# A change to a kernel

A Trainium2 kernel in raw Bass. Each change is traced through the code before it is run; then its result is given, and at the end why.

## The inputs

From the reference program:

~~~python
D_MODEL = 1024
BATCH = 1
SEQ = 512
DEPTH = 1
EPS = 1e-6
POOL_WINDOWS = (2, 4, 8, 16)
POOL_GROUPS = 4
POOL_WIDTH = D_MODEL // 2
POOL_GROUP_DIM = POOL_WIDTH // POOL_GROUPS
DN_HEADS = 8
DN_HEAD_DIM = 128
DN_WIDTH = DN_HEADS * DN_HEAD_DIM
CONV_WIDTH = 4
CHUNK = 64
PEER_HEADS = 8
N_KEYS = 128
N_EXPERTS = N_KEYS * N_KEYS
PEER_TOPK = 16
PEER_HALF = 128
PEER_QUERY_DIM = 2 * PEER_HALF
PEER_BLOCK = 64
SPLIT_POINTS = (
    POOL_WIDTH,
    POOL_WIDTH + 3 * DN_WIDTH,
    POOL_WIDTH + 4 * DN_WIDTH,
    POOL_WIDTH + 4 * DN_WIDTH + DN_HEADS,
    POOL_WIDTH + 4 * DN_WIDTH + 2 * DN_HEADS,
    POOL_WIDTH + 4 * DN_WIDTH + 2 * DN_HEADS + D_MODEL,
)
IN_COLS = POOL_WIDTH + 4 * DN_WIDTH + 2 * DN_HEADS + 2 * D_MODEL
HEAD_DIM = 64
NSA_HEADS = 8
NSA_KV_HEADS = 2
SWA_HEADS = 8
SWA_KV_HEADS = 2
CMP_BLOCK = 32
CMP_STRIDE = 16
CMP_HIDDEN = 256
SLC_BLOCK = 64
N_SELECT = 16
NSA_WINDOW = 512
SWA_WINDOW = 128
Q_BLOCK = 128
RMS_EPS = 1e-6
NEG = -1e30
def setup_inputs(seed=0):
    out = dict(first_inputs(seed))
    for name, value in second_inputs(seed + 1).items():
        if name != "x":
            out[name + "_2"] = value
    return out
def setup_inputs(seed=0):
    import zlib
    import numpy as np
    out = dict(_drawn_inputs(seed))
    spreads = {}
    factors = {'b_ada_2': 4.03, 'g_post_2': 2.67, 'pe_cmp_k_2': 64.0, 'pe_cmp_v_2': 8.0}
    for name, (base, spread) in spreads.items():
        noise = np.random.default_rng([zlib.crc32(name.encode()), seed]).standard_normal(out[name].shape)
        drawn = base * np.exp(spread * noise) if base else spread * noise
        out[name] = __import__('jax').numpy.asarray(drawn.astype(out[name].dtype))
    for name, factor in factors.items():
        out[name] = (out[name] * factor).astype(out[name].dtype)
    return out
~~~

## The kernel

This version passes the check below. Parts that the changes do not touch are left out, as marked.

~~~python
import numpy as np
import concourse.bass as bass
from concourse import mybir
from contextlib import ExitStack
D = 1024
S = 512
P = 128
KT = D // P
TT = S // P
HEADS = 8
HD = 128
TOPK = 16
RING = 8
EPS = 1e-6
EXPERTS_A = 128
# ... lines 16 to 40 left out
STREAM = {}
# ... lines 42 to 45 left out
    STREAM[_n] = _at
# ... lines 47 to 53 left out
def program(nc, x_in, stream, params_in, consts_in, keys_in, out):
# ... lines 55 to 58 left out
    hidden_dram = nc.dram_tensor("hidden", [EXPERTS_A, P, S], f32).ap()
    gate_dram = nc.dram_tensor("gate_matrix", [CD, P, EXPERTS_A, BLOCK_T], f32).ap()
    with ExitStack() as ctx:
# ... lines 62 to 70 left out
        ring = sb("ring", RING * 1024)[:, :].rearrange("p (s n) -> p s n", s=RING)
        RS = sb("rstd", S)
        small = sb("small", 1024)
        work_at = -(-nc.sbuf_base // 32) * 32
        work = sb("work", 31600)
        ps = ctx.enter_context(nc.psum_tensor("ps", [P, 8, 512], f32))
# ... lines 77 to 97 left out
        XT = view(acts, 0, KT, S)
        XN = view(acts, KT * S, KT, S)
# ... lines 100 to 107 left out
        w_mix, w_ffn, w_final, w_mid, w_sum, w_post = (sm.take(KT) for x in range(6))
# ... lines 109 to 138 left out
        PICK_AT = r2.at
        keys = r2.take(16, P)
        SC, SC2, CAND2 = r2.take(2, TT, P), r2.take(TT, P), r2.take(TT, 128)
        V1, I1 = r2.take(TT, 16, TOPK), r2.take(TT, 16, TOPK)
        BITS = r2.take(4, 512)
        assert r2.at == PICK_AT + 8192
        PICK = [nc.alloc_sbuf_tensor_at(f"pick_{z}", [P, TOPK * 512], mybir.dt.bfloat16, offset=work_at + 4 * (PICK_AT + 4096 * z))[:, :]
                .rearrange("p (j n) -> p j n", j=TOPK) for z in range(2)]
        CAND, I1F = r2.take(TT, 128), r2.take(TT, 16, TOPK)
        CAND_FLAT = CAND.rearrange("p c n -> p (c n)")
        TOP, POS, PF = r2.take(TT, 8, TOPK), r2.take(TT, 8, TOPK), r2.take(2, TT, 8, TOPK)
        GSUM = r2.take(TT, 8)
        IDENT_H = nc.alloc_sbuf_tensor_at("ident_half", [P, P], mybir.dt.bfloat16, offset=work_at + 4 * r2.at)[:, :]
# ... lines 152 to 155 left out
        def split_at(name, base, at, *dims):
            t = nc.alloc_sbuf_tensor_at(name, [P, int(np.prod(dims))], mybir.dt.float32r, offset=base + 4 * at)
            return view(t, 0, *dims)
        XH, XL = split_at("x_hi", work_at, 0, KT, S), split_at("x_lo", work_at, 4096, KT, S)
        DH, RING_LO = split_at("down_hi", work_at, 28672, 2, 1024), split_at("ring_lo", ring_at, 0, RING, 1024)
# ... lines 161 to 166 stand in the diff
        GG = view(work, 24576, 2, CD, GROUP, BLOCK_T)
        ROW, YTOK = view(work, 0, ROWS, 1024), view(work, ROWS * 1024, 1024)
        HID_L, W_L = view(work, ROWS * 1024 + 1024, P), view(work, ROWS * 1024 + 1024 + P, P)
# ... lines 170 to 176 left out
        X_LO = split_at("xn_lo", acts_at, KT * S, KT, S)
        W_NEXT1 = split_at("w_hi_1_next", work_at, 20 * S, 1024)
        X_HI1, W_HI1 = split_at("xn_hi_1", acts_at, 0, KT, S), split_at("w_hi_1", work_at, IN_HI, 2, 1024)
        BA_HI, BA_LO = split_at("ba_hi", work_at, IN_HI + 2048, KT * 16), split_at("ba_lo", work_at, IN_HI + 2176, KT * 16)
# ... lines 181 to 185 left out
        W_NEXT2 = split_at("w_hi_2_next", work_at, r5.at + KT * S + 2048, 1024)
# ... lines 187 to 198 left out
        w_loaded = [sem(f"w_loaded_{s}") for s in range(RING)]
        tile_done = sem("tile_done")
        bank_free = [sem(f"bank_free_{b}") for b in range(4)]
# ... lines 202 to 205 left out
        norm_sq, norm_acc, norm_sum, norm_part = sem("norm_sq"), sem("norm_acc"), sem("norm_sum"), sem("norm_part")
# ... lines 207 to 229 left out
        sc_done, sc_ready, topk_done, cand_ready = (sem(n) for n in (
            "sc_done", "sc_ready", "topk_done", "cand_ready"))
        cand_used, picked, ident_half = sem("cand_used"), sem("picked"), sem("ident_half_ready")
# ... lines 233 to 242 left out
        x_hi, x_lo, prod_done = (sem(n) for n in ("x_hi", "x_lo", "prod_done"))
# ... lines 244 to 252 left out
        tile_hi, tile_lo, ba_hi, ba_lo = sem("tile_hi"), sem("tile_lo"), sem("ba_hi"), sem("ba_lo")
# ... lines 254 to 282 left out
        DOWN0, UP0 = STREAM["experts"], STREAM["experts"] + EXPERTS_A
        def up_bank(d):
            return 7 - d
        def fill_seq(f):
            return STREAM["fill_0"] if f == 0 else STREAM["fill_1"] if f == 1 else STREAM["fill_2"] + f - 2
        def in2_seq(t):
            return STREAM["w_in_2"] + t if t < 25 else fill_seq(t - 25)
        def filled_in(u, places):
            return [4 + (3 * u + p) // KT for p in places if (3 * u + p) % KT == KT - 1]
        def nth(base, later):
# ... lines 293 to 301 stand in the diff
        X_IN, X_DELTA, X_MERGED, X_IN2, X_ATTN, X_MERGED2 = range(6)
        block = ctx.enter_context(nc.Block())
        @block.sync
        def _(sp):
            sp.wait_ge(x_part[3], 16)
            for s in range(RING):
                sp.dma_start(ring[:, s, :], stream[s, :, :]).then_inc(w_loaded[s], 16)
                if s == 2:
                    sp.dma_start(consts[:, 2 * P:], consts_in[:, 2 * P:]).then_inc(consts_loaded, 16)
            e0 = STREAM["experts"]
            na, nd = STREAM["ada"], STREAM["dn_up"]
            for a, b, at in ((RING, na, RING), (na, nd, na + 32), (nd, e0, na), (e0, e0 + RING, e0)):
                with sp.Fori(0, (b - a) // RING) as i:
                    for s in range(RING):
                        sp.wait_ge(tile_done, i * RING + (a - RING + s + 1))
                        sp.dma_start(ring[:, s, :], stream[ds(i * RING + (at + s), 1), :, :]
                                     .rearrange("o p n -> p (o n)")).then_inc(w_loaded[s], 16)
# ... lines 319 to 328 left out
            with sp.Fori(0, 15) as p:
                for s in range(RING):
                    sp.wait_ge(tile_done, p * RING + (DOWN0 + s + 1))
                    sp.dma_start(ring[:, s, :], stream[ds(p * 16 + (e0 + 16 + s - (4 if s < 4 else 0)), 1), :, :]
                                 .rearrange("o p n -> p (o n)")).then_inc(w_loaded[s], 16)
                    store_hidden(s, p)
            for s in range(RING):
                sp.wait_ge(tile_done, DOWN0 + 120 + s + 1)
                sp.dma_start(ring[:, s, :], stream[e0 + 8 + s + (0 if s < 4 else 4), :, :]).then_inc(w_loaded[s], 16)
# ... lines 338 to 345 left out
            with sp.Fori(0, 14) as p:
                for s in range(RING):
                    sp.wait_ge(tile_done, p * RING + (UP0 + s + 1))
                    sp.dma_start(ring[:, s, :], stream[ds(p * 16 + (e0 + 24 + s + (0 if s < 4 else 4)), 1), :, :]
                                 .rearrange("o p n -> p (o n)")).then_inc(w_loaded[s], 16)
# ... lines 351 to 353 left out
            for s in range(RING):
                sp.wait_ge(tile_done, UP0 + 112 + s + 1)
                sp.dma_start(ring[:, s, :], stream[e0 + 248 + s, :, :]).then_inc(w_loaded[s], 16)
# ... lines 357 to 366 left out
            for n in range(STREAM["w_in_2"], N_STREAM):
# ... lines 368 to 375 left out
                sp.dma_start(ring[:, n % RING, :], stream[dram_of(n), :, :]).then_inc(w_loaded[n % RING], 16)
# ... lines 377 to 380 left out
            for k in range(KT):
# ... lines 382 to 385 left out
                sp.dma_start(out[:, k * S:(k + 1) * S], XT[:, k, :]).then_inc(out_written, 16)
            sp.wait_ge(out_written, 16 * KT)
        @block.gpsimd
        def _(pool):
# ... lines 390 to 398 left out
            for g in range(4):
                pool.wait_ge(bank_free[g], 1)
# ... lines 401 to 452 left out
            for d in range(KT):
                pool.wait_ge(bank_free[d % 4], (60 + d) // 4 + 1)
                g_.tensor_tensor(XN[:, d, :], GT[:, d, :], GT[:, 8 + d, :], ALU.add).then_inc(merged, 1)
            add_squares(SQ1, norm_sq, SQ_FFN, norm_acc)
# ... lines 457 to 463 stand in the diff
                g_.tensor_tensor(CAND[:, :, 64:112].rearrange("p c (a b) -> p c a b", a=12),
                                 over(a[:, :, 4:16], 3, 4), over(b[:, :, 0:4], 2, 12), ALU.add).then_inc(cand_ready, 1)
            with pool.Fori(0, ND // 16) as j:
# ... lines 467 to 499 left out
            for m in range(108, 113):
                pool.wait_ge(bank_free[m % 4], m // 4 + 1)
# ... lines 502 to 516 left out
            for d in range(KT):
                pool.wait_ge(bank_free[(121 + d) % 4], (121 + d) // 4 + 1)
                g_.tensor_tensor(XN[:, d, :], GT2[:, d, :], GT2[:, 8 + d, :], ALU.add).then_inc(merged, 1)
            add_squares(SQ1, norm_sq, SQ_POST, norm_acc)
            pool.wait_ge(final_part, KT)
            for k in range(1, KT, 2):
                pool.wait_ge(post_mul, k + 1)
                g_.tensor_tensor(XT[:, k, :], XT[:, k, :], ZZ[:, k, :], ALU.add).then_inc(out_odd, 1)
            pool.wait_ge(dup_done, 64)
        @block.scalar
        def _(act):
# ... lines 528 to 534 left out
            def tile_high(n0, t, dst, i=None, own=None):
                n, later = n0 + t, 0 if i is None else i
                act.wait_ge(w_loaded[n % RING], later * 16 + 16 * (n // RING + 1))
                if t >= 2 and own is None:
                    act.wait_ge(tile_done, later * 8 + (n - 1))
                nc.scalar.activation(dst[:, t % 2, :] if own is None else own, ring[:, n % RING, :], ACT.Copy)\
                    .then_inc(tile_hi, 1)
            def x_high(k, src, dst):
                nc.scalar.activation(dst[:, k, :], src[:, k, :], ACT.Copy).then_inc(xn_hi, 1)
# ... lines 544 to 597 left out
            for u in range(16):
# ... lines 599 to 601 left out
                take(36 + u, GT[:, u, :], ACT.Sigmoid).then_inc(bank_free[u % 4], 1)
# ... lines 603 to 623 left out
            for r in range(HEADS // 2):
# ... lines 625 to 639 left out
                def ktok(p, h, s, b):
                    act.wait_ge(dT[p].sem, dT[p].done(r, "turn"))
                    nc.scalar.activation(four(s.kt), ps[:, b, :], ACT.Copy).then_inc(dA[p].sem, 1)
# ... lines 643 to 649 left out
                def lts(p, h, s, b):
                    act.wait_ge(dT[p].sem, dT[p].done(r, "lt"))
                    nc.scalar.activation(four(s.df), ps[:, b + 2, :], ACT.Copy).then_inc(dA[p].sem, 1)
# ... lines 653 to 658 left out
                for l in range(1, LEVELS):
                    def x(p, h, s, b):
                        act.wait_ge(dT[p].sem, dT[p].done(r, f"x{l}"))
                        nc.scalar.activation(four(s.x), ps[:, b, :], ACT.Copy).then_inc(dA[p].sem, 1)
                    each(x)
                for c in range(TT):
                    def vn(p, h, s, b):
                        act.wait_ge(dT[p].sem, dT[p].done(r, f"v{c}"))
                        nc.scalar.activation(s.vn, ps[:, b + 1, 0:P], ACT.Copy).then_inc(dA[p].sem, 1)
# ... lines 668 to 684 left out
            act.dma_start(view(acts, 0, KT * S), x_in).then_inc(x_loaded, 16)
            act.wait_ge(tile_done, nd)
            for p0 in ADA_PART:
# ... lines 688 to 693 stand in the diff
                    tile_high(nd, t + 2, W_HID)
                if t == KT - 1:
                    tile_high(nd, t + 3, W_HID, None, W_NEXTD)
                if t < KT:
                    act.wait_ge(merged, t + 1)
                    x_high(t, XN, M_HI1)
                else:
# ... lines 701 to 706 stand in the diff
                act.wait_ge(norm_part, KT + k + 1)
# ... lines 708 to 715 stand in the diff
                    act.wait_ge(tile_done, STREAM["query"] + hz + 1)
# ... lines 717 to 722 stand in the diff
                    if q >= 2:
# ... lines 724 to 731 stand in the diff
            def gelu(a, i=None, stride=16):
                act.wait_ge(tile_done, nth((DOWN0 + a + 1, stride), i))
                if a >= 2:
                    act.wait_ge(hidden_stored[a % 2], nth((16 * (a // 2), 8 * stride), i))
                nc.scalar.activation(GE[:, a % 2, :], ps[:, a % 2, :], ACT.Gelu).then_inc(gelu_done, 1)
            def high_up(b, i=None):
                act.wait_ge(w_loaded[b % RING], nth((16 * ((UP0 + b) // RING + 1), 16), i))
                if b >= 4:
                    act.wait_ge(tile_done, nth((UP0 + b - 3, 8), i))
                nc.scalar.activation(UH[:, b % 4, :], ring[:, b % RING, :], ACT.Copy).then_inc(up_hi, 1)
# ... lines 742 to 764 stand in the diff
                            nc.scalar.activation(GB[:, par, :, t:t + 4],
                                                 ps[:, 4 + t // 4 % 4, :].rearrange("p (t i) -> p i t", t=4), ACT.Copy)\
                                .then_inc(gate_out, 1)
# ... lines 768 to 775 stand in the diff
                act.wait_ge(gate_written[par], 16 * (CD // 2) + 16)
            for a in range(120, 128):
                if a + 2 < EXPERTS_A:
                    high_down(a + 2)
                gelu(a)
# ... lines 781 to 786 left out
            with act.Fori(0, 14) as i:
# ... lines 788 to 793 left out
            n0 = STREAM["w_in_2"]
            nc.scalar.activation(zero_exp[:, 3:4], eps_norm, ACT.Sqrt)
            act.wait_ge(weights_ready, 2)
            for d in range(KT):
                act.wait_ge(acc_done, 8 + d + 1)
                nc.scalar.activation(XN[:, d, :], XT[:, d, :], ACT.Square, scale=w_sum[:, d:d + 1]).then_inc(norm_sq, 1)
# ... lines 800 to 805 left out
            for k in range(KT):
                act.wait_ge(norm_part, 2 * KT + k + 1)
                nc.scalar.activation(X_HI2[:, k, :], XN[:, k, :], ACT.Identity, bias=mod[:, k:k + 1]).then_inc(xn_hi, 1)
            def fill_high(t):
                n, prev = in2_seq(t), in2_seq(t - 2)
                act.wait_ge(w_loaded[n % RING], 16 * (n // RING + 1))
                act.wait_ge(tile_done, prev + 1)
                nc.scalar.activation(W_HI2[:, t % 2, :], ring[:, n % RING, :], ACT.Copy).then_inc(tile_hi, 1)
            for u in range(21):
# ... lines 815 to 822 left out
                take(92 + u, dst, ACT.Silu if 8 <= u < 16 else ACT.Copy).then_inc(bank_free[u % 4], 1)
            for t in range(23, 27):
                fill_high(t)
            def fill_take(f):
# ... lines 827 to 829 left out
                nc.scalar.activation(FG[:, f % 2, :], ps[:, 3, :], ACT.Copy).then_inc(fill_free, 1)
                if f + 2 < 16:
                    fill_high(25 + f + 2)
            act.wait_ge(tile_done, STREAM["v_tok"] + 4)
# ... lines 834 to 837 left out
            for kv in range(2):
                act.wait_ge(tile_done, STREAM["cmp_k1" if kv == 0 else "cmp_v1"] + 4)
# ... lines 840 to 925 left out
        def _(dve):
# ... lines 927 to 937 left out
            def scaled(k, src, dst, weight, bank=SUM_BANK):
                return v.scalar_tensor_tensor(dst[:, k, :], src[:, k, :], weight[:, k:k + 1], ps[:, bank, :],
                                              ALU.mult, ALU.mult)
# ... lines 941 to 1019 left out
            for r in range(HEADS // 2):
# ... lines 1021 to 1059 left out
                def level0(p, h, s, b):
                    dve.wait_ge(dA[p].sem, dA[p].done(r, "lts"))
                    link(v.tensor_tensor(s.tt, s.df, over(const("block")[:, 0:P], 1, TT), ALU.mult))
                    v.tensor_tensor(s.tt, over(ident, 1, TT), s.tt, ALU.subtract).then_inc(dV[p].sem, 1)
# ... lines 1064 to 1119 left out
            for d in range(KT):
                dve.wait_ge(tile_done, nd + d + 1)
                v.tensor_tensor(GT[:, 8 + d, :], GT[:, 8 + d, :], ps[:, d % 4, :], ALU.mult)\
                    .then_inc(bank_free[d % 4], 1)
# ... lines 1124 to 1127 left out
                x_low(X_MERGED, d, XN, M_HI1, X_LO)
# ... lines 1129 to 1131 left out
            last.then_inc(ada_read, 1)
            dve.wait_ge(ada_read, 1)
            link(v.scalar_tensor_tensor(g_eff, mod[:, 8:16], 1.0, param("g_pre"), ALU.add, ALU.mult))
# ... lines 1135 to 1190 stand in the diff
            flat = posu.rearrange("p c h k -> p (c h k)")
            bits = [BITS[:, x, :].bitcast(u32) for x in range(4)]
            for dst, op, n in zip(bits, (ALU.logical_shift_right,) * 2 + (ALU.bitwise_and,) * 2, (4, 2, 12, 3)):
# ... lines 1194 to 1196 left out
            link(v.scalar_tensor_tensor(first, bits[1], 12.0, bits[0], ALU.subtract, ALU.max))
            link(v.scalar_tensor_tensor(second, first, 4.0, bits[2], ALU.is_lt, ALU.mult))
            link(v.tensor_tensor(second, second, bits[3], ALU.add))
            dve.wait_ge(sc_done, 16)
# ... lines 1201 to 1207 stand in the diff
                for j in range(TOPK):
# ... lines 1209 to 1222 stand in the diff
            link(last)
            v.tensor_copy(TILE_Q, SEL_L[:, 0, :])
            v.tensor_scalar(LOOK_T, SEL_L[:, 0, :], float(EXPERTS_A - GROUP), -float(GROUP), ALU.is_ge, ALU.mult)
            link(v.tensor_tensor(TILE_L, ident, iota, ALU.mult))
            link(v.tensor_reduce(COL_L, TILE_L, AX.X, ALU.add))
            link(v.tensor_scalar(TILE_Q, TILE_Q, 2, None, ALU.logical_shift_right))
            link(v.tensor_tensor(LOOK_T, LOOK_T, SEL_L[:, 0, :], ALU.add))
# ... lines 1230 to 1240 stand in the diff
                for x in range(16):
                    for u in (0, 4):
                        t, slot = 8 * x + u, 8 * (x % 2) + u
                        dve.wait_ge(token_mm, i * 128 + (t + 4))
# ... lines 1245 to 1253 stand in the diff
                if b % GROUP == 0:
                    dve.wait_ge(hidden_loaded[g % 2], nth((16 * (g // 2 + 1), 16), i))
                    dve.wait_ge(gate_loaded[g % 2], nth((16 * (g // 2 + 1), 16), i))
                h = HD_IN[:, g % 2, b % GROUP, :].rearrange("p (c t) -> p c t", t=BLOCK_T)
                v.tensor_tensor(h, h, GG[:, g % 2, :, b % GROUP, :], ALU.mult).then_inc(prod_done, 1)
            def low_up(b, i=None):
                dve.wait_ge(up_hi, nth((b + 1, 8), i))
                v.tensor_tensor(UL[:, b % 4, :], ring[:, b % RING, :], UH[:, b % 4, :].bitcast(f32), ALU.subtract)\
                    .then_inc(up_lo, 1)
            def low_act(b, i=None):
                dve.wait_ge(w_hi, nth((b + 1, 8), i))
                v.tensor_tensor(WL[:, b % 4, :], HD_IN[:, b // GROUP % 2, b % GROUP, :], WH[:, b % 4, :].bitcast(f32),
                                ALU.subtract).then_inc(w_done, 1)
# ... lines 1267 to 1300 left out
            for d in range(KT):
                dve.wait_ge(y_done, d + 1)
                v.tensor_tensor(XT[:, d, :], XT[:, d, :], ps[:, up_bank(d), :], ALU.add).then_inc(acc_done, 1)
# ... lines 1304 to 1317 left out
            for k in range(KT + 1):
                if k < KT:
                    scaled(k, XT, XN, w_mid).then_inc(norm_part, 1)
                if k:
                    dve.wait_ge(xn_hi, 8 * X_IN2 + k)
                    v.scalar_tensor_tensor(X_LO[:, k - 1, :], XN[:, k - 1, :], mod[:, k - 1:k],
                                           X_HI2[:, k - 1, :].bitcast(f32), ALU.add, ALU.subtract).then_inc(xn_lo, 1)
            def fill_low(t):
                n = in2_seq(t)
                dve.wait_ge(tile_hi, SPLIT_BEFORE[n0] + t + 1)
                v.tensor_tensor(RING_LO[:, n % RING, :], ring[:, n % RING, :], W_HI2[:, t % 2, :].bitcast(f32),
                                ALU.subtract).then_inc(tile_lo, 1)
            for t in range(3, 25):
# ... lines 1331 to 1333 left out
                if 7 <= t < 7 + KT:
                    dve.wait_ge(norm_bc, SUM_FINAL)
                    scaled(t - 7, XT, XT, w_final, FINAL_BANK).then_inc(final_part, 1)
# ... lines 1337 to 1451 left out
        def _(pe):
            def mm(o, lhsT, rhs, start=True, stop=True):
                return nc.tensor.matmul(o, lhsT, rhs, start=start, stop=stop, skip_group_check=True)
            def weights(n):
                pe.wait_ge(w_loaded[n % RING], 16 * (n // RING + 1))
                return ring[:, n % RING, :]
            def project(n, m, x):
                w = weights(n)
                pe.wait_ge(bank_free[m % 4], m // 4)
                for k in range(KT):
                    last = mm(ps[:, m % 4, :], w[:, k * P:(k + 1) * P], x[:, k, :], k == 0, k == KT - 1)
                last.then_inc(tile_done, 1)
            def three(o, wh, wl, xh, xl, first, last):
                mm(o, wh, xh, first, False)
                mm(o, wh, xl, False, False)
                return mm(o, wl, xh, False, last)
            def project_split(n0, t, m, j, wh, x, i=None, odd=0, own=None):
# ... lines 1469 to 1472 left out
                for k in range(KT):
                    if i is None:
                        pe.wait_ge(xn_lo, 8 * j + k + 1)
                    ks = slice(k * P, (k + 1) * P)
# ... lines 1477 to 1487 left out
            def project_half_split(n0, t, m, k0):
                s = (n0 + t) % RING
                pe.wait_ge(tile_lo, SPLIT_BEFORE[n0] + t + 1)
                for o in range(2):
                    pe.wait_ge(bank_free[(m + o) % 4], (m + o) // 4)
                    for k in range(4):
                        pe.wait_ge(xn_lo, 8 * X_ATTN + k0 + k + 1)
                        ks = slice(o * 512 + k * P, o * 512 + (k + 1) * P)
# ... lines 1496 to 1498 left out
            def project_pair(n0, t, m, j, hi, x, order=range(KT), odd=0):
                for k in order:
                    pe.wait_ge(xn_lo, 8 * j + k + 1)
                    ks = slice(k * P, (k + 1) * P)
# ... lines 1503 to 1543 left out
            for c in range(TT):
                cs = slice(c * P, (c + 1) * P)
                for k in range(KT):
                    ks = slice(k * 16, (k + 1) * 16)
# ... lines 1548 to 1566 left out
            for r in range(HEADS // 2):
# ... lines 1568 to 1575 left out
                def spread(p, h, s, b):
                    pe.wait_ge(dV[p].sem, dV[p].done(r, "rd"))
                    mm(ps[:, b, :], ones, s.sq[:, 0, :])
                    mm(ps[:, b + 1, :], ones, s.sq[:, 1, :]).then_inc(dT[p].sem, 1)
# ... lines 1580 to 1595 left out
                def decay(p, h, s, b):
                    pe.wait_ge(dV[p].sem, dV[p].done(r, "gu"))
                    pe.wait_ge(dA[p].sem, dA[p].done(r, "ktok"))
                    mm(ps[:, b, :], ones, s.gu.rearrange("p c t -> p (c t)")).then_inc(dT[p].sem, 1)
# ... lines 1600 to 1629 left out
                for c in range(TT):
                    def pq(p, h, s, b):
                        pe.wait_ge(dV[p].sem, dV[p].done(r, f"o{c - 1}"))
                        mm(ps[:, b, 0:P], QKV[:, 8 + h, c * P:(c + 1) * P], s.state)
                        mm(ps[:, b, P:2 * P], QKV[:, h, c * P:(c + 1) * P], s.state).then_inc(dT[p].sem, 1)
                    def vnew(p, h, s, b):
                        pe.wait_ge(dV[p].sem, dV[p].done(r, f"r{c}" if c else f"u{LEVELS - 1}"))
                        mm(ps[:, b + 1, 0:P], s.tt[:, c, :], s.r if c else s.vb[:, 0, :]).then_inc(dT[p].sem, 1)
# ... lines 1638 to 1651 left out
            project_pair(STREAM["dn_up"], 0, 60, X_DELTA, W_HID, (Z_HI, Z_LO))
            for u in range(2, 8):
                if u == 3:
                    pe.wait_ge(ada_rows, 1)
                project_split(STREAM["dn_up"], u, 60 + u, X_DELTA, W_HID, (Z_HI, Z_LO), own=W_NEXTD if u == 2 else None)
            for t in range(24):
                p0 = ADA_PART[t // 8]
                last = mm(ps[:, ADA_BANK[t // 8], t:t + 1], ADA_ROWS[p0:p0 + 1, (t % 8) * P:(t % 8 + 1) * P], ones[p0:p0 + 1, 0:1])
            last.then_inc(ada_turned, 1)
            project_pair(STREAM["dn_up"], 8, 68, X_MERGED, W_HID, (M_HI1, X_LO))
            for u in range(10, 16):
                project_split(STREAM["dn_up"], u, 60 + u, X_MERGED, W_HID, (M_HI1, X_LO), own=W_NEXTD if u == 10 else None)
            sum_squares(SQ1, norm_acc, 2, norm_sq, SQ_FFN)
            spread_rstd(SUM_FFN)
# ... lines 1666 to 1682 stand in the diff
                    pe.wait_ge(sc_ready, q - 3)
                for c in range(TT):
                    last = mm(ps[:, 4 + q % 4, c * P:(c + 1) * P], QP[:, q % 4, c * P:(c + 1) * P], keys[:, q, :])
                last.then_inc(sc_done, 1)
            for b in range(2):
                pe.wait_ge(bank_free[b], 23)
            def hidden(a, i=None, stride=16):
                pe.wait_ge(down_lo, nth((a + 1, stride), i))
                if a >= 2:
                    pe.wait_ge(gelu_done, nth((a - 1, stride), i))
                for k in range(KT):
                    ks = slice(k * P, (k + 1) * P)
                    last = three(ps[:, a % 2, :], DH[:, a % 2, ks], RING_LO[:, a % RING, ks], XH[:, k, :], XL[:, k, :],
                                 k == 0, k == KT - 1)
                last.then_inc(tile_done, 1)
            def gate_tokens(x, i):
                for u in range(8):
                    t, slot = 8 * x + u, 8 * (x % 2) + u
                    if u % 4 == 0:
                        pe.wait_ge(gate_out, i * 32 + (t // 4 + 1))
                        pe.wait_ge(gated_a, i * 32 + (t // 4 + 1))
# ... lines 1704 to 1711 stand in the diff
            for z, bank in ((0, 4), (1, 5)):
                for j in range(TOPK):
                    pe.wait_ge(picked, z * TOPK + j + 1)
                    for c in range(TD):
# ... lines 1716 to 1735 stand in the diff
            def expert_part(b, d):
                dd = slice(d * P, (d + 1) * P)
                return three(ps[:, up_bank(d), 0:ND], UH[:, b % 4, dd], UL[:, b % 4, dd], WH[:, b % 4, :], WL[:, b % 4, :],
                             b == 0, b == EXPERTS_A - 1)
            def expert_ready(b, i=None):
                pe.wait_ge(up_lo, nth((b + 1, 8), i))
                pe.wait_ge(w_done, nth((b + 1, 8), i))
# ... lines 1743 to 1752 left out
            with pe.Fori(0, 14) as i:
# ... lines 1754 to 1780 left out
            def fill(n):
                for x in range(filled[0], filled[0] + n):
                    f, k = divmod(x, KT)
                    t, s = 25 + f, fill_seq(f) % RING
                    if k == 0:
                        pe.wait_ge(tile_lo, SPLIT_BEFORE[n0] + t + 1)
                        if f:
                            pe.wait_ge(fill_free, f)
                        else:
                            pe.wait_ge(bank_free[3], 28)
                    ks = slice(k * P, (k + 1) * P)
# ... lines 1792 to 1797 left out
            for j in range(4):
                t, n = 21 + j, STREAM["v_tok"] + j
                pe.wait_ge(tile_lo, SPLIT_BEFORE[n0] + t + 1)
                for c in range(TT):
                    cs = slice(c * P, (c + 1) * P)
# ... lines 1803 to 1821 left out
            for b in range(4):
                pe.wait_ge(bank_free[b], (113 - b + 3) // 4)
# ... lines 1824 to 1995 left out
~~~

## The check

Each version is built for the chip and then run in the instruction-level simulator with its race detector on. The run must end, and the outputs must be finite and agree with the reference within bounds. A version can fail by a data race, a semaphore race, a deadlock, NaN or inf, wrong values, a read of memory that it has not written, or a refusal by the build. The simulator fills memory that was never written with NaN and refuses most reads of bytes that still belong to an earlier tile. The race detector takes semaphore waits and drains, with what follows from them, as order. Queue order serves between TensorE's matmuls and transposes, except in the row-tile case below; on another engine it does not order a compute instruction's write after an earlier compute instruction's read, whatever the distance. It also counts as data races, when nothing orders them, two engines on one PSUM bank and 32-partition quadrant, reads included; two matmuls from different row tiles of one tiling mode into one bank and quadrant; and two Pool instructions in which different Q7 cores both read or both write the same 16 partitions, the cores being counted from each operand's start partition. A wait on an engine's compute instruction covers its earlier compute instructions. Most reads of SBUF or PSUM bytes last written under another tensor's name are refused, padding included.

## Change 1, to the kernel above

~~~diff
--- before.py
+++ after.py
@@ -161,6 +161,7 @@
         r3 = Region(work, 8192)
         ONE_A, ONE_B = r3.take(16, P), r3.take(16, P)
         GB = r3.take(2, EXPERTS_A, BLOCK_T)
+        W_NEXTQ = split_at("w_hi_q_next", work_at, PICK_AT + 6144, 1024)
         UH, UL = split_at("up_hi", work_at, 8192, 4, 1024), split_at("up_lo", work_at, 12288, 4, 1024)
         WH, WL = split_at("act_hi", work_at, 16384, 4, ND), split_at("act_lo", work_at, 16384 + 4 * ND, 4, ND)
         HD_IN = view(work, 20480, 2, GROUP, ND)
@@ -293,9 +294,13 @@
             return base[0] if later is None else later * base[1] + base[0]
         def pair_side(v, level, side):
             return v.rearrange("p (a s n) -> p a s n", s=2, n=2 ** level)[:, :, side, :]
-        IN_TILES, DN_TILES, IN2_TILES, OUT_TILES = 52, 16, 41, 16
-        SPLIT_BEFORE = {STREAM["w_in"]: 0, STREAM["dn_up"]: IN_TILES, STREAM["w_in_2"]: IN_TILES + DN_TILES,
-                        STREAM["o_nsa"]: IN_TILES + DN_TILES + IN2_TILES}
+        IN_TILES, DN_TILES, Q_TILES, IN2_TILES, OUT_TILES = 52, 16, 16, 41, 16
+        SPLIT_BEFORE = {STREAM["w_in"]: 0, STREAM["dn_up"]: IN_TILES, STREAM["query"]: IN_TILES + DN_TILES,
+                        STREAM["w_in_2"]: IN_TILES + DN_TILES + Q_TILES,
+                        STREAM["o_nsa"]: IN_TILES + DN_TILES + Q_TILES + IN2_TILES}
+        TOKEN_TILE = 24
+        def query_tile(t):
+            return W_NEXTQ if t == 2 else DH[:, t % 2, :]
         SUM_BANK, FINAL_BANK = 7, 6
         SQ_MIX, SQ_FFN, SQ_MID, SQ_POST = (KT * x for x in range(4))
         SUM_MIX, SUM_FFN, SUM_MID, SUM_FINAL, SUM_POST = range(1, 6)
@@ -457,7 +462,7 @@
             for h in range(8):
                 pool.wait_ge(topk_done, 2 * h + 2)
                 if h:
-                    pool.wait_ge(cand_used, h)
+                    pool.wait_ge(cand_used, 2 * h)
                 a, b = V1[:, :, 2 * h, :], V1[:, :, 2 * h + 1, :]
                 g_.tensor_tensor(CAND[:, :, 0:64].rearrange("p c (a b) -> p c a b", a=4),
                                  over(a[:, :, 0:4], 3, 16), over(b, 2, 4), ALU.add)
@@ -688,6 +693,13 @@
                 last = nc.scalar.activation(ADA_ROWS[p0:p0 + 1, :].rearrange("p (b n) -> p b n", b=2),
                                             ps[p0:p0 + 1, 3:8:4, :], ACT.Copy)
             last.then_inc(ada_rows, 1)
+            nq = STREAM["query"]
+            def query_high(t):
+                n = nq + t
+                act.wait_ge(w_loaded[n % RING], 16 * (n // RING + 1))
+                if t >= 3:
+                    act.wait_ge(tile_done, n - 1)
+                nc.scalar.activation(query_tile(t), ring[:, n % RING, :], ACT.Copy).then_inc(tile_hi, 1)
             for t in range(DN_TILES):
                 act.wait_ge(tile_done, nd + t + 1)
                 if t + 2 < DN_TILES and t not in (0, KT):
@@ -701,6 +713,8 @@
                     d = t - KT
                     act.wait_ge(bank_free[d % 4], (68 + d) // 4 + 1)
                     square(d, XT, SQ1, norm_sq)
+                if t in (11, 12, 13):
+                    query_high(t - 11)
             act.dma_start(keys.rearrange("p a b -> p (a b)"), keys_in).then_inc(keys_loaded, 16)
             root(SUM_FFN, SUM_BANK, eps_norm)
             for k in range(KT):
@@ -708,8 +722,7 @@
                 nc.scalar.activation(XH[:, k, :], XN[:, k, :], ACT.Copy).then_inc(x_hi, 1)
             def high_down(a, i=None, stride=16):
                 act.wait_ge(w_loaded[a % RING], nth((16 * ((DOWN0 + a) // RING + 1), 2 * stride), i))
-                if a >= 2:
-                    act.wait_ge(tile_done, nth((DOWN0 + a - 1, stride), i))
+                act.wait_ge(tile_done, nth((DOWN0 + a - 1, stride), i))
                 nc.scalar.activation(DH[:, a % 2, :], ring[:, a % RING, :], ACT.Copy).then_inc(down_hi, 1)
             for hz in range(17):
                 if hz < 16:
@@ -717,6 +730,10 @@
                     if hz >= 4:
                         act.wait_ge(sc_done, hz - 3)
                     take(76 + hz, QP[:, hz % 4, :], ACT.Copy).then_inc(bank_free[hz % 4], 1)
+                    if 1 <= hz < 14:
+                        query_high(hz + 2)
+                    elif hz >= 14:
+                        high_down(hz - 14)
                 if hz:
                     q = hz - 1
                     act.wait_ge(sc_done, q + 1)
@@ -724,8 +741,6 @@
                         act.wait_ge(topk_done, q - 1)
                     nc.scalar.activation(SC[:, q % 2, :, :].rearrange("p c t -> p (c t)"), ps[:, 4 + q % 4, :],
                                          ACT.Copy).then_inc(sc_ready, 1)
-                    if q in (12, 13):
-                        high_down(q - 12)
             nc.scalar.activation(zero_exp[:, 0:1], ea[:, 0:1], ACT.Copy).then_inc(gate_out, 4)
             nc.scalar.activation(zero_exp[:, 1:2], ea[:, 0:1], ACT.Copy).then_inc(gate_written[0], 16)
             nc.scalar.activation(zero_exp[:, 2:3], ea[:, 0:1], ACT.Copy).then_inc(gate_written[1], 16)
@@ -742,23 +757,23 @@
             def high_act(b, i=None):
                 act.wait_ge(prod_done, nth((b + 1, 8), i))
                 nc.scalar.activation(WH[:, b % 4, :], HD_IN[:, b // GROUP % 2, b % GROUP, :], ACT.Copy).then_inc(w_hi, 1)
-            for a in range(16):
+            for a in range(TOKEN_TILE):
                 high_down(a + 2)
                 gelu(a)
-                if a == 3:
+                if a == 12:
                     act.wait_ge(gd_ready, 1)
                     nc.scalar.activation(TOP.rearrange("p c h k -> p (c h k)"), view(CAND_FLAT, 0, 512), ACT.Exp)\
                         .then_inc(ge_ready, 1)
                 for n, dst in enumerate((I1T, I2T, GTT)):
-                    if a == (9, 9, 10)[n]:
+                    if a == (17, 17, 18)[n]:
                         act.wait_ge(turned, n + 1)
                         nc.scalar.activation(dst, ps[:, 4 + n, 0:ND], ACT.Copy).then_inc(turned_read, 1)
             with act.Fori(0, 3) as i:
                 for par in range(2):
                     act.wait_ge(gate_written[par], i * 16 + 16)
                     for x in range(8):
-                        high_down(16 + 8 * par + x + 2, i)
-                        gelu(16 + 8 * par + x, i)
+                        high_down(TOKEN_TILE + 8 * par + x + 2, i)
+                        gelu(TOKEN_TILE + 8 * par + x, i)
                         for u in (0, 4):
                             t = 8 * x + u
                             act.wait_ge(token_mm, i * 128 + (par * 64 + t + 4 + 16))
@@ -768,8 +783,8 @@
                     act.wait_ge(gate_out, i * 32 + (16 * (par + 1) + 4))
                     act.dma_start(gate_dram[ds(i * 2 + par, 1), :, :, :].rearrange("o p i t -> p (o i t)"),
                                   GB[:, par, :, :].rearrange("p i t -> p (i t)")).then_inc(gate_written[par], 16)
-            with act.Fori(0, 7) as i:
-                for a in range(64, 72):
+            with act.Fori(0, 6) as i:
+                for a in range(TOKEN_TILE + 48, TOKEN_TILE + 56):
                     high_down(a + 2, i, 8)
                     gelu(a, i, 8)
             for par in range(2):
@@ -1135,56 +1150,70 @@
             v.tensor_tensor(w_mid, w_final, g_eff, ALU.mult)
             v.scalar_tensor_tensor(w_post, param("g_post"), float(np.sqrt(D)), mod[:, 16:24], ALU.mult, ALU.mult)
             dve.wait_ge(x_loaded, 16)
+            nq = STREAM["query"]
+            def query_low(t):
+                n = nq + t
+                dve.wait_ge(tile_hi, SPLIT_BEFORE[nq] + t + 1)
+                v.tensor_tensor(RING_LO[:, n % RING, :], ring[:, n % RING, :], query_tile(t).bitcast(f32),
+                                ALU.subtract).then_inc(tile_lo, 1)
             for d in range(KT):
                 if d and d + 10 < DN_TILES:
                     tile_low(nd, d + 10, W_HID)
                 dve.wait_ge(tile_done, STREAM["mix_out"] + d + 1)
                 v.tensor_tensor(XT[:, d, :], XT[:, d, :], ps[:, d % 4, :], ALU.add).then_inc(bank_free[d % 4], 1)
+                if d in (4, 5, 6):
+                    query_low(d - 4)
             for b in range(4):
                 dve.wait_ge(bank_free[b], 19)
             rstd(SUM_FFN)
             dve.wait_ge(norm_bc, SUM_FFN)
-            for k in range(KT):
-                scaled(k, XT, XN, w_ffn).then_inc(norm_part, 1)
-            for k in range(KT):
-                dve.wait_ge(x_hi, k + 1)
-                v.tensor_tensor(XL[:, k, :], XN[:, k, :], XH[:, k, :].bitcast(f32), ALU.subtract).then_inc(x_lo, 1)
+            for k in range(KT + 1):
+                if k < KT:
+                    scaled(k, XT, XN, w_ffn).then_inc(norm_part, 1)
+                if k:
+                    dve.wait_ge(x_hi, k)
+                    v.tensor_tensor(XL[:, k - 1, :], XN[:, k - 1, :], XH[:, k - 1, :].bitcast(f32), ALU.subtract)\
+                        .then_inc(x_lo, 1)
             def low_down(a, i=None, stride=16):
                 dve.wait_ge(down_hi, nth((a + 1, stride), i))
                 v.tensor_tensor(RING_LO[:, a % RING, :], ring[:, a % RING, :], DH[:, a % 2, :].bitcast(f32), ALU.subtract)\
                     .then_inc(down_lo, 1)
             i1u, posu = I1.bitcast(u32), POS.bitcast(u32)
             def top16(sources, spare, values, indices, sig):
-                for c in range(TT):
+                for c in range(len(sources)):
                     last = v.max(values[c][:, 0:8], sources[c])
                 link(last)
-                for c in range(TT):
+                for c in range(len(sources)):
                     v.max_index(indices[c][:, 0:8], values[c][:, 0:8], sources[c])
-                for c in range(TT):
+                for c in range(len(sources)):
                     last = v.match_replace(spare[c], values[c][:, 0:8], sources[c], -3.0e38)
                 link(last)
-                for c in range(TT):
+                for c in range(len(sources)):
                     last = v.max(values[c][:, 8:16], spare[c])
                 link(last)
-                for c in range(TT):
+                for c in range(len(sources)):
                     last = v.max_index(indices[c][:, 8:16], values[c][:, 8:16], spare[c])
                 last.then_inc(sig, 1)
-            def pick(h):
-                dve.wait_ge(cand_ready, h + 1)
-                top16([CAND[:, c, 0:112] for c in range(TT)], [CAND2[:, c, 0:112] for c in range(TT)],
-                      [TOP[:, c, h, :] for c in range(TT)], [posu[:, c, h, :] for c in range(TT)], cand_used)
+            def half_pick(n):
+                h, cs = n // 2, range(2) if n % 2 == 0 else range(2, TT)
+                if n % 2 == 0:
+                    dve.wait_ge(cand_ready, h + 1)
+                top16([CAND[:, c, 0:112] for c in cs], [CAND2[:, c, 0:112] for c in cs],
+                      [TOP[:, c, h, :] for c in cs], [posu[:, c, h, :] for c in cs], cand_used)
             for q in range(16):
+                if q < 13:
+                    query_low(q + 3)
+                elif q < 15:
+                    low_down(q - 13)
                 dve.wait_ge(sc_ready, q + 1)
                 top16([SC[:, q % 2, c, :] for c in range(TT)], [SC2[:, c, :] for c in range(TT)],
                       [V1[:, c, q, :] for c in range(TT)], [i1u[:, c, q, :] for c in range(TT)], topk_done)
-                if q % 2 == 0 and q:
-                    pick(q // 2 - 1)
-                if q in (12, 13, 14):
-                    low_down(q - 12)
-            low_down(3)
-            pick(7)
-            low_down(4)
-            dve.wait_ge(cand_used, 8)
+            low_down(2)
+            for n in range(16):
+                half_pick(n)
+                if n % 3:
+                    low_down(3 + n // 3 * 2 + n % 3 - 1)
+            dve.wait_ge(cand_used, 16)
             dve.wait_ge(topk_done, 16)
             v.tensor_copy(IDENT_H, ident).then_inc(ident_half, 1)
             link(v.tensor_copy(I1F, i1u))
@@ -1201,7 +1230,7 @@
             gtmp = view(CAND_FLAT, 0, TT, 8, TOPK)
             v.tensor_tensor(gtmp, TOP, TOP[:, :, :, 0:1].broadcast_to([P, TT, 8, TOPK]), ALU.subtract)\
                 .then_inc(gd_ready, 1)
-            low_down(5)
+            low_down(13)
             for z in range(2):
                 rank = PF[:, z, :, :, :].rearrange("p c h k -> p (c h) k")
                 idx = I1F.rearrange("p c (h z) j -> p (c h) z j", z=2)[:, :, z, :]
@@ -1209,14 +1238,14 @@
                     v.scalar_tensor_tensor(PICK[z][:, j, :].rearrange("p (n k) -> p n k", k=TOPK), rank, float(j),
                                            over(idx[:, :, j], 2, TOPK), ALU.is_equal, ALU.mult).then_inc(picked, 1)
                     if j % 8 == 7:
-                        low_down(6 + 2 * z + j // 8)
+                        low_down(14 + 2 * z + j // 8)
             dve.wait_ge(ge_ready, 1)
             link(v.tensor_reduce(GSUM, TOP, AX.X, ALU.add))
             link(v.reciprocal(GSUM, GSUM))
             v.tensor_tensor(TOP, TOP, over(GSUM, 3, TOPK), ALU.mult).then_inc(gate_ready, 1)
             dve.wait_ge(gate_ready, 1)
             v.tensor_copy(GATE_L, TOP[:, TD, :, :].rearrange("p h k -> p (h k)"))
-            low_down(10)
+            low_down(18)
             dve.wait_ge(picked, 2 * TOPK)
             for z in range(2):
                 last = v.tensor_reduce(SEL_L[:, z, :], PICK[z][:, :, ND:S].rearrange("p j n -> p n j"), AX.X, ALU.add)
@@ -1230,11 +1259,11 @@
             link(v.scalar_tensor_tensor(TILE_L, TILE_Q, float(GROUP), LOOK_T, ALU.mult, ALU.add))
             link(v.scalar_tensor_tensor(LOOK_T, TILE_L, float(P), SEL_L[:, 1, :], ALU.mult, ALU.add))
             v.tensor_scalar(ROW_IDX, LOOK_T, float((STREAM["experts"] + 8) * P), None, ALU.add)
-            low_down(11)
+            low_down(19)
             link(v.scalar_tensor_tensor(TILE_L, SEL_L[:, 0, :], float(P), SEL_L[:, 1, :], ALU.mult, ALU.add))
             link(v.tensor_scalar(LOOK_T, TILE_L, float(S), float(ND), ALU.mult, ALU.add))
             v.tensor_scalar(HID_IDX, LOOK_T, COL_L, None, ALU.add).then_inc(index_ready, 1)
-            for a in range(12, 18):
+            for a in range(20, 26):
                 low_down(a)
             dve.wait_ge(turned_read, 3)
             with dve.Fori(0, 3) as i:
@@ -1245,9 +1274,9 @@
                         for one, key, ready in ((ONE_A, I1T, onehot_a), (ONE_B, I2T, onehot_b)):
                             v.tensor_tensor(one[:, slot:slot + 4, :], over(iota, 1, 4), over(key[:, ds(i * 128 + t, 4)], 2, P),
                                             ALU.is_equal).then_inc(ready, 1)
-                    low_down(16 + x + 2, i)
-            with dve.Fori(0, 7) as i:
-                for a in range(64, 72):
+                    low_down(TOKEN_TILE + x + 2, i)
+            with dve.Fori(0, 6) as i:
+                for a in range(TOKEN_TILE + 48, TOKEN_TILE + 56):
                     low_down(a + 2, i, 8)
             def product(b, i=None):
                 g = b // GROUP
@@ -1666,17 +1695,27 @@
             pe.wait_ge(ada_read, 1)
             for b in range(2):
                 pe.wait_ge(bank_free[b], 19)
+            nq = STREAM["query"]
             for k in range(KT):
-                pe.wait_ge(norm_part, KT + k + 1)
+                pe.wait_ge(x_lo, k + 1)
+                ks = slice(k * P, (k + 1) * P)
                 for o in range(2):
-                    w = weights(STREAM["query"] + o) if k == 0 else ring[:, (STREAM["query"] + o) % RING, :]
-                    last = mm(ps[:, o, :], w[:, k * P:(k + 1) * P], XN[:, k, :], k == 0, k == KT - 1)
+                    if k == 0:
+                        pe.wait_ge(tile_lo, SPLIT_BEFORE[nq] + o + 1)
+                    last = three(ps[:, o, :], query_tile(o)[:, ks], RING_LO[:, (nq + o) % RING, ks], XH[:, k, :], XL[:, k, :],
+                                 k == 0, k == KT - 1)
                     if k == KT - 1:
                         last.then_inc(tile_done, 1)
             pe.wait_ge(keys_loaded, 16)
             for hz in range(1, 17):
                 if 1 < hz < 16:
-                    project(STREAM["query"] + hz, 76 + hz, XN)
+                    pe.wait_ge(tile_lo, SPLIT_BEFORE[nq] + hz + 1)
+                    pe.wait_ge(bank_free[hz % 4], (76 + hz) // 4)
+                    for k in range(KT):
+                        ks = slice(k * P, (k + 1) * P)
+                        last = three(ps[:, hz % 4, :], query_tile(hz)[:, ks], RING_LO[:, (nq + hz) % RING, ks], XH[:, k, :],
+                                     XL[:, k, :], k == 0, k == KT - 1)
+                    last.then_inc(tile_done, 1)
                 q = hz - 1
                 pe.wait_ge(bank_free[(76 + q) % 4], (76 + q) // 4 + 1)
                 if q >= 4:
@@ -1704,8 +1743,7 @@
                         pe.wait_ge(onehot_b, i * 32 + (t // 4 + 1))
                     mm(ps[:, 4 + t // 4 % 4, (t % 4) * P:(t % 4 + 1) * P], ONE_B[:, slot, :], ONE_A[:, slot, :])\
                         .then_inc(token_mm, 1)
-            pe.wait_ge(x_lo, KT)
-            for a in range(9):
+            for a in range(17):
                 hidden(a)
             pe.wait_ge(sc_ready, 16)
             pe.wait_ge(ident_half, 1)
@@ -1716,20 +1754,20 @@
                         last = mm(ps[:, bank, c * P:(c + 1) * P], PICK[z][:, j, c * P:(c + 1) * P], IDENT_H,
                                   j == 0 and c == 0, j == TOPK - 1)
                 last.then_inc(turned, 1)
-            hidden(9)
+            hidden(17)
             pe.wait_ge(gate_ready, 1)
             for c in range(TD):
                 last = nc.tensor.transpose(ps[:, 6, c * P:(c + 1) * P], TOP[:, c, :, :].rearrange("p h k -> p (h k)"), ident)
             last.then_inc(turned, 1)
-            for a in range(10, 16):
+            for a in range(18, TOKEN_TILE):
                 hidden(a)
             pe.wait_ge(turned_read, 3)
             with pe.Fori(0, 3) as i:
                 for x in range(16):
-                    hidden(16 + x, i)
+                    hidden(TOKEN_TILE + x, i)
                     gate_tokens(x, i)
-            with pe.Fori(0, 7) as i:
-                for a in range(64, 72):
+            with pe.Fori(0, 6) as i:
+                for a in range(TOKEN_TILE + 48, TOKEN_TILE + 56):
                     hidden(a, i, 8)
             for a in range(120, 128):
                 hidden(a)
~~~

### Trace

1. The diff in order:
- `W_NEXTQ`: a float32r alias, 1024 words at PICK_AT+6144.
- `Q_TILES`, a new `SPLIT_BEFORE` table, `TOKEN_TILE`, and `query_tile`, which gives DH[t%2] or W_NEXTQ.
- Pool: `cand_used` is waited at 2*h.
- Act: `query_high` is called at t = 11, 12, 13 of the DN loop and at hz 1..13. `high_down` always waits on `tile_done`, and is called at hz 14 and 15. The token loops shift to 24 and the tail Fori goes from 7 trips to 6.
- DVE: `query_low` is called at d = 4, 5, 6 and q 0..12. Scaling and XL are interleaved, picks are split in half, and the `low_down` calls are renumbered.
- PE: query becomes a three-product split using XH/XL, with `tile_lo` waits. The hidden loops are renumbered.

2. W_NEXTQ placement. From PICK_AT, keys take 2048 words, SC, SC2 and CAND2 take 2048, V1 and I1 take 2048, and BITS takes 2048. So PICK_AT+6144 is BITS rows 0 and 1. BITS is first written after all the picks, and that is behind `sc_ready` 16, which follows PE's query tile 2. PICK[1] is later still. The bytes' earlier tenants in the DN phase are in left-out lines, so nothing is concluded about them.

3. Stream numbers. `mix_out` is nd+8, and DN has 16 tiles, so query starts at nd+16. `SPLIT_BEFORE` is 52 for dn_up, 68 for query, 84 for w_in_2 and 125 for o_nsa. The waits name their tiles only if every `tile_hi` and `tile_lo` increment comes in tile order, because the waits are pure counts (`SPLIT_BEFORE[..] + t + 1`).

4. Is `tile_hi` raised in tile order on the Scalar queue? The loop is `for t in range(DN_TILES)`, with `if t + 2 < DN_TILES and t not in (0, KT)`: `tile_high(nd, t + 2, W_HID)`, plus t+3 at t=7. Tiles 0, 1 and 2 come before it.
- t=1..6 gives 3..8, t=7 gives 9 and 10, t=9 gives 11, and t=10 gives 12.
- t=11 gives tile 13, which brings `tile_hi` to 52+14 = 66. Then `query_high(0)` brings it to 67.
- t=12 gives tile 14 (68), then query 1 (69).
- t=13 gives tile 15 (70), then query 2 (71).
Tile 14 is meant to be the increment to 67, but query 0 supplies it. The order is broken.

5. Who waits for 67? DVE at d=4 runs `tile_low(nd, 14, W_HID)`. Its body is left out. Its sibling `fill_low`, and the new `query_low`, both wait `tile_hi` at SPLIT_BEFORE + t + 1, and the table exists for that, so the wait is 52+15 = 67. Could another DVE wait hold it back? At d=3 DVE waited for `tile_done` mix_out+4 = nd+12 and did its add. Nothing printed between that and `tile_low` 14 waits for more.

6. When does Act make tile 14's high half? At t=12 it is behind `act.wait_ge(tile_done, nd + 13)`, and `tile_high`'s own wait, n-1 = nd+13, agrees. Query 0's high half at t=11 needs only `tile_done` nd+12, bank_free from DVE's d=3 add, and its own load. So while PE is still in tile 12, `tile_hi` can be 67 and DVE may go.

7. What DVE touches then: it reads W_HID[0], still tile 12's high half, which Act later overwrites with no wait on this DVE read. It also reads ring slot (nd+14)%8 and writes RING_LO. The only printed wait for that slot's load is Act's `w_loaded` wait inside `tile_high` 14, which DVE has no longer followed. Query 0 waited for the load of slot nd%8. So the DVE access is unordered against Act's coming write of W_HID and read of the ring slot.

8. Does the same recur? At d=5 `tile_low` 15 waits 68. `query_low(0)` before it waited 69, which query 1 supplies, while tile 15's high half waits for `tile_done` nd+14 at t=13. Again DVE runs ahead. On PE, tile 15 would wait `tile_lo` 68. The DVE order is low 14 (67), query 0 (68), low 15 (69), so the count is one short there too.

9. Could it deadlock first? `query_low(0)` needs 69 from Act at t=12. Act there needs `bank_free[0]` 19, which DVE's d=4 add gives before `query_low(0)`. That add needs tile 12, whose halves are already made. No cycle.

10. Query phase. `query_high(t)` for t≥3 waits n-1, so tile t-2 is done. t=3 reuses DH[1] after tile 1. t=4 reuses DH[0], last used by tile 0. PE waits `x_lo` k+1 and `tile_lo`, and the banks by `bank_free` (76+hz)//4: hz=2 needs 19, hz=15 needs 22. The SUM_BANK reads in `scaled` all precede `x_lo` 8, before keys reach bank 7.

11. Interleaved scaling. `scaled(k)` raises `norm_part`, Act writes XH[k], and DVE waits `x_hi` k for index k-1. This has no cycle.

12. Handover to experts. `high_down(0)` at hz=14 waits DOWN0-1, so query 14 is finished with DH[0]. `high_down(1)` waits DOWN0. Query's last `query_low` is 15 at q=12, and lows 0 and 1 follow at q=13 and 14.

13. Picks. n=1 and 2 give lows 3 and 4, n=4 and 5 give 5 and 6, and n=13 and 14 give 11 and 12. Then come 13, 14..17, 18, 19 and 20..25, with no gap. `cand_used` is 2 per head. Pool's wait for 2*h covers both halves.

14. Act at a=12 waits `gd_ready`, which DVE raises after low 12 with only highs up to 14 needed. At a=17 it waits `turned`, which needs picks behind lows 14..17, made by a=15. The ranges are 24+48 = 72, then 6*8 up to 120, alike on the three engines.

15. Weighing. Only the DN interleave fails, and the counts allow it whatever the timings. The mixed order also risks a stale-name read, since Act's `tile_high` 14 would read `ring` bytes that DVE has rewritten as RING_LO, and wrong values. However, DVE's access is unordered against that same read by Act, so a data race is likely reported first. The remaining doubt is the unprinted body of `tile_low`. The forecast is a data race on ring slot nd+14 or on W_HID.

Verdict before the run: it fails with a data race (chance of passing: 6 in 100).

### Result

The version failed with a data race.

~~~text
RaceCondition: Single-core race (core 0)
READ(ring) without proper synchronization with prior op WRITE(ring_lo_55) which is DVE instruction #585, but this READ is only synchronized with DVE instructions through #584.
Prior Instruction I-6662 : DVE TensorTensor wait:S[tile_hi]>=67 out=[dt.float32r@ring_lo_55_set+6144:[[8192, 128], [1, 1024]]] in=[dt.float32@ring_set+6144:[[8192, 128], [1, 1024]], dt.float32@w_hi_d_73_set:[[2048, 128], [1, 1024]]] op=AluOpType.subtract  update:S[tile_lo]++1
Current Instruction I-3431 : ACT Activation wait:S[tile_done]>=93 out=[dt.float32r@w_hi_d_73_set:[[2048, 128], [1, 1024]]] in=[dt.float32@ring_set+6144:[[8192, 128], [1, 1024]], 0, 1, 0] func=ActivationFunctionType.Copy  update:S[tile_hi]++1
~~~

## Trying a fix

Steps 4 to 8 found this: DVE's `tile_hi` 67 wait passed before Act's tile 14 copy, which waits `tile_done` 93. The message shows `ring_lo_55` overwriting that slot. Both queues need tile order: the query calls must follow tile 15 on Act and, by step 8, DVE.

~~~diff
--- before.py
+++ after.py
@@ -714,6 +714,6 @@
                     act.wait_ge(bank_free[d % 4], (68 + d) // 4 + 1)
                     square(d, XT, SQ1, norm_sq)
-                if t in (11, 12, 13):
-                    query_high(t - 11)
+                if t in (13, 14, 15):
+                    query_high(t - 13)
             act.dma_start(keys.rearrange("p a b -> p (a b)"), keys_in).then_inc(keys_loaded, 16)
             root(SUM_FFN, SUM_BANK, eps_norm)
@@ -1162,6 +1162,6 @@
                 dve.wait_ge(tile_done, STREAM["mix_out"] + d + 1)
                 v.tensor_tensor(XT[:, d, :], XT[:, d, :], ps[:, d % 4, :], ALU.add).then_inc(bank_free[d % 4], 1)
-                if d in (4, 5, 6):
-                    query_low(d - 4)
+                if d in (5, 6, 7):
+                    query_low(d - 5)
             for b in range(4):
                 dve.wait_ge(bank_free[b], 19)
~~~

Tiles 14 and 15 now supply 67 and 68, and queries 0 to 2 supply 69 to 71, in the same order on Act and DVE. Each DVE add comes before the matching query low half, so Act's `bank_free` 19 waits are met and no cycle appears. The totals stay at 16 query tiles. The remaining risk is the left-out placement of earlier tenants of DH and `W_NEXTQ`; the later writes can only narrow it. Chance of passing: 86 in 100.

The patched version passed the check.

The pass confirms in the simulator the order of both patched queues; the patched version was not run on a chip. The patch cures the fault, and no run tested either hunk alone. It gives up overlap: query 2's high half now waits for `tile_done` nd+16, the end of the last DN tile, where the change had nd+14. The forecast's remark on earlier tenants of DH and `W_NEXTQ` leans on left-out lines.

## Why change 1 failed

The deciding rule comes from the code: the waits are pure counts, so a count names a tile only if both queues keep tile order. Before the change no query tile joined these semaphores, and the DN tiles were raised in order without a break. A chip is exposed as well. The engines are independent processors, and nothing stops DVE from subtracting tile 12's high half and Scalar from then copying the residual as the weight. That is not run.

The trace in hindsight. The forecast was right. Step 4 decided it, with steps 5 to 7.

Step 14 is wrong in two places, and harmlessly. It says "which needs picks behind lows 14..17". The last pick (z=1, j=15) is issued before `low_down(17)`, so the picks stand behind lows up to 16. The same step's "only highs up to 14 needed" asks for too much: `gd_ready` is raised before `low_down(13)`, so highs up to 12 are enough.

Step 5 rested on the left-out body of `tile_low`; the message settles its wait, its output and its inputs. Step 7 lists the reported pair, the ring slot read by Scalar, among several. Step 8's `tile_lo` disorder on DVE follows from the printed lines and the message's `update:S[tile_lo]++1`, though PE's wait for DN tile 15 stands in left-out lines; the patched version lacks the disorder. The pass in the simulator supports steps 10 to 13 and the rest of step 14 there; step 9 concerns the failing order, which the patched version does not have.

To carry over. When new tiles join an existing counted semaphore, list the producer's increments and the consumer's waits in issue order across the join, and check that the increments counted by each waited number include that of the tile it stands for, on every engine of the chain.
